# A change to a kernel

A Trainium2 kernel in Tile. Each change is traced through the code before it is run; then its result is given, and at the end why.

## The inputs

From the reference program:

~~~python
D_MODEL = 1024
BATCH = 1
SEQ = 512
DEPTH = 2
HEAD_DIM = 64
EPS = 1e-6
N_BRANCH = 3
CONV_WIDTH = D_MODEL
CONV_KERNEL = 31
RET_HEADS = 4
RET_QK_DIM = D_MODEL // RET_HEADS
RET_V_DIM = 2 * RET_QK_DIM
RET_CHUNK = 128
RET_THETA = 10000.0
ATTN_HEADS = D_MODEL // HEAD_DIM
ATTN_KV_HEADS = 4
ATTN_WINDOW = 128
ATTN_BLOCK = 128
ROPE_THETA = 500000.0
ROPE_DIM = HEAD_DIM // 4
IN_SPLITS = (
    2 * CONV_WIDTH,
    CONV_WIDTH,
    RET_HEADS * RET_QK_DIM,
    RET_HEADS * RET_QK_DIM,
    RET_HEADS * RET_V_DIM,
    RET_HEADS * RET_V_DIM,
    ATTN_HEADS * HEAD_DIM,
    ATTN_KV_HEADS * HEAD_DIM,
    ATTN_KV_HEADS * HEAD_DIM,
    ATTN_HEADS * HEAD_DIM,
    N_BRANCH * D_MODEL,
)
IN_WIDTH = sum(IN_SPLITS)
kernel_name = 'hybrid_conv_retention_swa_encoder'
_drawn_inputs = setup_inputs
def setup_inputs(seed: int = 0) -> dict:
    key = jax.random.key(seed)
    ks = jax.random.split(key, 18)
    nrm = jax.random.normal
    f32 = jnp.float32
    ret_base = jnp.log(-jnp.log1p(-(2.0 ** (-5.0 - jnp.arange(RET_HEADS, dtype=f32)))))
    return {
        'x': nrm(ks[0], (BATCH, SEQ, D_MODEL), f32),
        'norm_g': 1.0 + 0.02 * nrm(ks[1], (DEPTH, D_MODEL), f32),
        'w_in': nrm(ks[2], (DEPTH, D_MODEL, IN_WIDTH), f32) * D_MODEL ** -0.5,
        'b_gate': 0.1 * nrm(ks[3], (DEPTH, N_BRANCH * D_MODEL), f32),
        'conv_dw': nrm(ks[4], (DEPTH, CONV_KERNEL, CONV_WIDTH), f32) * CONV_KERNEL ** -0.5,
        'conv_b': 0.02 * nrm(ks[5], (DEPTH, CONV_WIDTH), f32),
        'conv_ln_g': 1.0 + 0.02 * nrm(ks[6], (DEPTH, CONV_WIDTH), f32),
        'conv_ln_b': 0.02 * nrm(ks[7], (DEPTH, CONV_WIDTH), f32),
        'ret_decay': ret_base + 0.05 * nrm(ks[8], (DEPTH, 2, RET_HEADS), f32),
        'q_norm_g': 1.0 + 0.02 * nrm(ks[9], (DEPTH, HEAD_DIM), f32),
        'k_norm_g': 1.0 + 0.02 * nrm(ks[10], (DEPTH, HEAD_DIM), f32),
        'attn_sink': 0.5 * nrm(ks[11], (DEPTH, ATTN_HEADS), f32),
        'w_conv_out': nrm(ks[12], (DEPTH, CONV_WIDTH, D_MODEL), f32) * CONV_WIDTH ** -0.5,
        'w_ret_out': nrm(ks[13], (DEPTH, RET_HEADS * RET_V_DIM, D_MODEL), f32) * (RET_HEADS * RET_V_DIM) ** -0.5,
        'w_attn_out': nrm(ks[14], (DEPTH, ATTN_HEADS * HEAD_DIM, D_MODEL), f32) * (ATTN_HEADS * HEAD_DIM) ** -0.5,
        'w_out': nrm(ks[15], (DEPTH, D_MODEL, D_MODEL), f32) * D_MODEL ** -0.5,
    }
def setup_inputs(seed=0):
    import zlib
    import numpy as np
    out = dict(_drawn_inputs(seed))
    spreads = {}
    factors = {'b_gate': 2.757,
     'conv_b': 5.323,
     'conv_ln_g': 8.0,
     'conv_ln_b': 8.0,
     'q_norm_g': 8.0,
     'k_norm_g': 8.0,
     'attn_sink': 8.0}
    for name, (base, spread) in spreads.items():
        noise = np.random.default_rng([zlib.crc32(name.encode()), seed]).standard_normal(out[name].shape)
        drawn = base * np.exp(spread * noise) if base else spread * noise
        out[name] = __import__('jax').numpy.asarray(drawn.astype(out[name].dtype))
    for name, factor in factors.items():
        out[name] = (out[name] * factor).astype(out[name].dtype)
    return out
~~~

## The kernel

This version passes the check below. Parts that the changes do not touch are left out, as marked.

~~~python
# ... lines 1 to 5 stand in the diff
import concourse.tile as tile
from concourse import mybir
from concourse.bass_utils import run_bass_kernel_spmd as _run
F32 = mybir.dt.float32
F32R = mybir.dt.float32r
AF = mybir.ActivationFunctionType
ALU = mybir.AluOpType
AX = mybir.AxisListType
PSUM = bass.MemoryType.PSUM
DEPTH, S, D, P = 2, 512, 1024, 128
NK = D // P
EPS = 1e-6
TAPS = 31
# ... lines 19 to 30 stand in the diff
    def __init__(self, a, b):
        self.t = (a, b)
    def __getitem__(self, k):
        return self.t[k // 4][:, k % 4, :]
class Builder:
    def __init__(self, tc, ctx, io):
        self.tc, self.nc, self.io = tc, tc.nc, io
        self.keys = []
        pool = lambda name, bufs, **kw: ctx.enter_context(tc.tile_pool(name=name, bufs=bufs, **kw))
        self.const = pool("const", 1)
# ... lines 41 to 45 left out
        self.whp = pool("whp", 3)
        self.wlp = pool("wlp", 3)
        self.small = pool("small", 2)
        self.psum = pool("psum", 8, space=PSUM)
        self.dram = pool("dram", 1, space=bass.MemoryType.DRAM)
# ... lines 51 to 59 stand in the diff
        return Pair(self.t8(name + "a", dt), self.t8(name + "b", dt))
    def t2(self, name, dt=F32):
        return self.mid.tile([P, S], dt, name=name, tag="t2")
    def ps(self, name):
        return self.psum.tile([P, S], F32, name=name, tag="ps")
    def load_w(self, i):
        if i < DEPTH * NSUB and i not in self.raw:
            t = self.rawp.tile([P, 1024], F32, name="wraw", tag="wraw")
            self.nc.sync.dma_start(out=t, in_=self.io["wpk"][i])
            self.raw[i] = t
    def split_w(self, i):
        if i < DEPTH * NSUB and i not in self.split:
            self.load_w(i)
            r = self.raw[i]
            wh = self.whp.tile([P, 1024], F32R, name="wh", tag="wh")
            wl = self.wlp.tile([P, 1024], F32R, name="wl", tag="wl")
            self.nc.scalar.copy(out=wh, in_=r)
            self.nc.vector.tensor_tensor(out=wl, in0=r, in1=wh.bitcast(F32), op=ALU.subtract)
            self.split[i] = (wh, wl)
    def weights(self, key):
        i = self.pos
        self.pos += 1
        self.keys.append(key)
        for j in range(i, i + 3):
            self.split_w(j)
        for j in range(i + 3, i + 6):
            self.load_w(j)
        return self.split.pop(i)
    def later(self, fn=None):
# ... lines 89 to 104 stand in the diff
        (ah, al), (bh, bl) = a, b
        self.mm(out, ah, bh, start, False)
        self.mm(out, ah, bl, False, False)
        self.mm(out, al, bh, False, stop)
    def coltile(self, col, evac):
        wh, wl = self.weights(("ct", self.l, col))
# ... lines 111 to 117 stand in the diff
        p = self.ps("pot")
        for k in range(NK):
            c = slice(k * P, (k + 1) * P)
            self.mm3(p, (wh[:, c], wl[:, c]), (src[0][k], src[1][k]), k == 0, k == NK - 1)
        self.later(lambda: evac(p))
    def tokens(self, kind, col, width, kper, evac):
        pt = [self.ps(f"ptk{t}") for t in range(4)]
        for kp in range(NK // kper):
            wh, wl = self.weights((kind, self.l, col, kp))
            for kk in range(kper):
                k = kp * kper + kk
# ... lines 129 to 135 stand in the diff
        if scale is None:
            nc.scalar.copy(out=hi, in_=src)
            nc.vector.tensor_tensor(out=lo, in0=src, in1=hi.bitcast(F32), op=ALU.subtract)
        else:
            nc.scalar.activation(out=hi, in_=src, func=AF.Copy, scale=scale)
            nc.vector.scalar_tensor_tensor(out=lo, in0=src, scalar=scale, in1=hi.bitcast(F32), op0=ALU.mult, op1=ALU.subtract)
    def token_sums(self, acc):
        p = self.ps("pss")
        for t in range(4):
            self.mm(p[:, t:t + 1], acc[:, t * P:(t + 1) * P], self.ones[:, 0:1], True, True)
        return p
    def token_rstd(self, p):
# ... lines 148 to 154 stand in the diff
            nc.vector.tensor_scalar(out=dg[:, t * P:(t + 1) * P], in0=self.ident, scalar1=r[:, t:t + 1], scalar2=None, op0=ALU.mult)
        return dg
    def spread(self, dg):
        p = self.ps("pbc")
        self.mm(p, self.ones, dg, True, True)
        return p
    def setup(self):
        nc, io = self.nc, self.io
        self.x = self.pair("x0")
        for k in range(NK):
            q = (nc.sync, nc.gpsimd)[k % 2]
            q.dma_start(out=self.x[k], in_=io["xT"][k])
        self.ones = self.const.tile([P, P], F32, name="ones")
# ... lines 168 to 174 stand in the diff
        self.ident = cst[:, K_ID:K_ID + P]
        self.mask = cst[:, K_MASK:K_MASK + 3 * P]
# ... lines 177 to 212 stand in the diff
        nc.scalar.activation(out=self.lg, in_=prm[:, O_RD:O_RD + 8], func=AF.Exp)
        nc.vector.tensor_scalar(out=self.lg[:, 0:4], in0=self.lg[:, 0:4], scalar1=-1.0, scalar2=None, op0=ALU.mult)
# ... lines 215 to 237 stand in the diff
        self.hilo(hi[:, base + 1, :], lo[:, base + 1, :], c)
    def toeplitz(self, h):
        nc = self.nc
        E = self.wide.tile([P, NTOE], F32, name="E", tag="wide")
        B = self.wide.tile([P, NTOE], F32, name="En", tag="wide")
        nc.sync.dma_start(out=E, in_=self.io["toe"][0])
        nc.sync.dma_start(out=B, in_=self.io["toe"][1])
        nc.scalar.activation(out=B, in_=B, func=AF.Copy, scale=self.lg[:, 4 + h:5 + h])
        nc.vector.scalar_tensor_tensor(out=E, in0=E, scalar=self.lg[:, h:h + 1], in1=B, op0=ALU.mult, op1=ALU.add)
        nc.scalar.activation(out=E, in_=E, func=AF.Exp)
        return E
    def conv_in(self, c):
        nc, prm = self.nc, self.prm
        hold = {}
        self.coltile(C_B + c * P, lambda p: hold.update(b=p))
        def evac(p):
# ... lines 254 to 261 stand in the diff
            w = prm[:, O_DW + c * TAPS + k:O_DW + c * TAPS + k + 1]
            if k == 0:
                nc.vector.tensor_scalar(out=self.y[c], in0=src, scalar1=w, scalar2=prm[:, O_CB + c:O_CB + c + 1], op0=ALU.mult, op1=ALU.add)
# ... lines 265 to 287 stand in the diff
            for kt in range(2):
                js = slice(j * P, (j + 1) * P)
                self.mm3(p, (qkh[:, 2 + kt, js], qkl[:, 2 + kt, js]), (qkh[:, kt, :], qkl[:, kt, :]), kt == 0, kt == 1)
            def sevac(p=p, j=j):
                pf = self.t2("pf")
                nc.vector.scalar_tensor_tensor(out=pf, in0=p, scalar=1.0 / 16.0, in1=E[:, 384 - j * P:896 - j * P], op0=ALU.mult, op1=ALU.mult)
                Ph.append(self.t2("Ph", F32R))
                Pl.append(self.t2("Pl", F32R))
                self.hilo(Ph[j], Pl[j], pf)
            old, self.pending = self.pending, sevac
            if old:
                old()
        gate = self.t8("gate")
        def gevac(p, kt):
            th = self.t2("th")
            nc.scalar.activation(out=th, in_=p, func=AF.Tanh, scale=0.5)
            nc.vector.scalar_tensor_tensor(out=gate[:, kt, :], in0=th, scalar=1.0, in1=p, op0=ALU.add, op1=ALU.mult)
# ... lines 305 to 307 left out
        mv = self.small.tile([P, 4, 2], F32, name="mv", tag="mv")
        on = self.t8("on")
        for t in range(4):
            for j in range(4):
                ts_ = slice(t * P, (t + 1) * P)
                self.mm3(pv[t], (Ph[j][:, ts_], Pl[j][:, ts_]), (vh[:, j, :], vl[:, j, :]), j == 0, j == 3)
            def pevac(t=t):
                st = self.small.tile([P, 6], F32, name="st", tag="st")
                nc.vector.bn_stats(out=st, in_=pv[t])
                nc.vector.bn_aggr(out=mv[:, t, :], in_=st)
            self.later(pevac)
        def norm():
            v = self.small.tile([P, 4], F32, name="gn_v", tag="gn_v")
            r = self.small.tile([P, 4], F32, name="gn_r", tag="gn_r")
            b = self.small.tile([P, 4], F32, name="gn_b", tag="gn_b")
            nc.vector.tensor_scalar(out=v, in0=mv[:, :, 1], scalar1=EPS, scalar2=None, op0=ALU.add)
            nc.gpsimd.tensor_tensor(out=r, in0=v, in1=self.mhalf[:, 0:4], op=ALU.pow)
# ... lines 325 to 337 stand in the diff
                nc.tensor.transpose(p[:, t * P:(t + 1) * P], on[:, t, kt * P:(kt + 1) * P], self.ident)
# ... lines 339 to 344 stand in the diff
                m = 2 * mp + mm
                p = self.ps("pro")
                for kt in range(4):
                    c = slice((mm * 4 + kt) * P, (mm * 4 + kt + 1) * P)
                    self.mm3(p, (wh[:, c], wl[:, c]), (ogh[:, kt, :], ogl[:, kt, :]), kt == 0, kt == 3)
                def oevac(p=p, m=m):
                    if h == 0:
                        nc.scalar.copy(out=self.merged[m], in_=p)
# ... lines 353 to 401 stand in the diff
            z = self.t2("z")
            th = self.t2("th")
            nc.vector.tensor_tensor(out=z, in0=y[k], in1=rb, op=ALU.mult)
            nc.vector.tensor_scalar(out=z, in0=z, scalar1=prm[:, O_LG + k:O_LG + k + 1], scalar2=prm[:, O_LB + k:O_LB + k + 1], op0=ALU.mult, op1=ALU.add)
            nc.scalar.activation(out=th, in_=z, func=AF.Tanh, scale=0.5)
            nc.vector.tensor_tensor(out=z, in0=z, in1=cg[k], op=ALU.mult)
# ... lines 408 to 416 stand in the diff
            c = O_BG + m
            nc.scalar.activation(out=th0[m], in_=p, func=AF.Tanh, scale=0.5, bias=prm[:, c:c + 1])
        def oevac(p, m):
            nc.vector.scalar_tensor_tensor(out=th0[m], in0=th0[m], scalar=1.0, in1=p, op0=ALU.add, op1=ALU.mult)
            nc.gpsimd.tensor_tensor(out=self.merged[m], in0=self.merged[m], in1=th0.pop(m), op=ALU.add)
# ... lines 422 to 427 stand in the diff
        for t in range(4):
            nc.scalar.copy(out=qn[:, 4 * t:4 * t + 4, :], in_=pt[t][:, :256].rearrange("p (h d) -> p h d", h=4))
        sq = scratch.rearrange("p a b -> p (a b)")[:, 0:1024]
        nc.scalar.activation(out=sq, in_=qn.rearrange("p a b -> p (a b)"), func=AF.Square)
        v = self.small.tile([P, 16], F32, name="qk_v", tag="qk_v")
        r = self.small.tile([P, 16], F32, name="qk_r", tag="qk_r")
        nc.vector.tensor_reduce(out=v, in_=sq.rearrange("p (a b) -> p a b", b=64), axis=AX.X, op=ALU.add)
        nc.vector.tensor_scalar(out=v, in0=v, scalar1=1.0 / 64, scalar2=EPS, op0=ALU.mult, op1=ALU.add)
        nc.gpsimd.tensor_tensor(out=r, in0=v, in1=self.mhalf, op=ALU.pow)
        nc.vector.tensor_tensor(out=qn, in0=qn, in1=r.unsqueeze(2).to_broadcast([P, 16, 64]), op=ALU.mult)
        nc.vector.tensor_tensor(out=qn, in0=qn, in1=gain.unsqueeze(1).to_broadcast([P, 16, 64]), op=ALU.mult)
        q4 = qn.rearrange("p (t h) d -> p t h d", t=4)
        uw = self.t2("rot")
# ... lines 441 to 443 left out
        nc.vector.tensor_tensor(out=u, in0=q4[:, :, :, 0:16], in1=rc, op=ALU.mult)
        for o in (0, 8):
            rs = self.rs[:, :, o:o + 8].unsqueeze(2).to_broadcast([P, 4, 4, 8])
            nc.vector.tensor_tensor(out=w[:, :, :, o:o + 8], in0=q4[:, :, :, 8 - o:16 - o], in1=rs, op=ALU.mult)
        nc.vector.tensor_tensor(out=q4[:, :, :, 0:16], in0=u, in1=w, op=ALU.add)
        return qn
    def transposes(self, stage, dst, eng):
        nc = self.nc
        st = stage.rearrange("p a b -> p (a b)").rearrange("p (a b) -> p a b", b=P)
        for t in range(4):
            p = self.ps("ptq")
            for h in range(4):
                nc.tensor.transpose(p[:, h * P:(h + 1) * P], st[:, 4 * t + h, :], self.ident)
            d = dst[:, :, t * P:(t + 1) * P]
            s = p.rearrange("p (h q) -> p h q", h=4)
            if eng == "act":
# ... lines 460 to 466 stand in the diff
        st = {}
        def kvevac(pt):
            for t in range(4):
                v = pt[t][:, 256:512].rearrange("p (g d) -> p g d", g=4)
                nc.scalar.copy(out=V[:, t, :, 0:64], in_=v)
                nc.vector.tensor_tensor(out=V[:, t, :, 64:128], in0=v, in1=V[:, t, :, 0:64].bitcast(F32), op=ALU.subtract)
            sh = self.t8("sh")
            sl = self.t8("sl")
            kn = self.qk_norm(pt, prm[:, O_KG:O_KG + 64], sh)
            dup = kn.unsqueeze(2).to_broadcast([P, 16, 2, 64])
            v4 = lambda s: s.rearrange("p a b -> p (a b)").rearrange("p (a c b) -> p a c b", c=2, b=64)
            nc.scalar.copy(out=v4(sh).bitcast(F32R), in_=dup)
            nc.vector.tensor_tensor(out=v4(sl).bitcast(F32R), in0=dup, in1=v4(sh), op=ALU.subtract)
            st["k"] = (sh, sl)
        def qevac(pt):
            sq = self.t8("stq")
            qn = self.qk_norm(pt, prm[:, O_QG:O_QG + 64], sq)
            s3 = sq.rearrange("p a b -> p (a b)").rearrange("p (a b) -> p a b", b=P)
# ... lines 485 to 521 stand in the diff
            moff = (b0 - (n - 1)) * P
            sc = self.wide.tile([P, 4, 385], F32, name="sc", tag="wide")
            m = self.small.tile([P, 4], F32, name="sm_m", tag="sm_m")
            nm = self.small.tile([P, 4], F32, name="sm_n", tag="sm_n")
            den = self.small.tile([P, 4], F32, name="sm_d", tag="sm_d")
            nc.gpsimd.tensor_copy(out=sc[:, :, w:w + 1], in_=prm[:, O_SINK + 4 * g:O_SINK + 4 * g + 4].unsqueeze(2))
            ps = []
            for h in range(4):
                p = self.ps("psa")
                lhs = qT[:, h, n * P:(n + 1) * P]
                self.mm(p[:, :w], lhs, kTh[:, g, b0 * P:b1 * P], True, False)
                self.mm(p[:, :w], lhs, kTl[:, g, b0 * P:b1 * P], False, True)
                ps.append(p)
            def soft():
                for h in range(4):
                    sk = prm[:, O_SINK + 4 * g + h:O_SINK + 4 * g + h + 1]
# ... lines 538 to 546 left out
        def C(i):
# ... lines 548 to 554 left out
            for p in pp:
                hi = self.t2("pth", F32R)
                lo = self.t2("ptl", F32R)
                self.hilo(hi, lo, p)
                pts.append((hi, lo))
        def Dv(i):
            g, n = steps[i]
            sc, b0, b1, pts = info.pop(i)
            p = self.ps("pao")
            nb = b1 - b0
            for b in range(nb):
                for q in range(2):
                    self.mm(p, V[:, b0 + b, g, :], pts[b][q], b == 0 and q == 0, b == nb - 1 and q == 1)
            def evac():
                tmp = self.t2("tmp")
                nc.scalar.copy(out=tmp[0:64, :], in_=p[64:128, :])
                pv_ = p.rearrange("p (c e q) -> p c e q", c=2, e=2)
                tv = tmp.rearrange("p (c e q) -> p c e q", c=2, e=2)
                half = og.t[g // 2][:, 2 * (g % 2):2 * (g % 2) + 2, n * P:(n + 1) * P]
                for e in range(2):
                    nc.vector.tensor_tensor(out=half[64 * e:64 * e + 64], in0=pv_[0:64, :, e, :], in1=tv[0:64, :, e, :], op=ALU.add)
                if n == 3:
# ... lines 577 to 604 stand in the diff
        og = self.og
        ogh = self.pair("ogh2", F32R)
        ogl = self.pair("ogl2", F32R)
        for k in range(8):
            self.hilo(ogh[k], ogl[k], og[k], 0.5)
        mh = self.pair("mh", F32R)
        ml = self.pair("ml", F32R)
        def oevac(p, m):
            t = self.t2("mt")
            nc.vector.scalar_tensor_tensor(out=t, in0=self.g2[m], scalar=1.0, in1=p, op0=ALU.add, op1=ALU.mult)
            nc.vector.tensor_tensor(out=t, in0=t, in1=self.merged[m], op=ALU.add)
            self.hilo(mh[m], ml[m], t, 0.5)
        for m in range(8):
            self.outtile("oa", m, (ogh, ogl), lambda p, m=m: oevac(p, m))
        self.flush()
        last = l == DEPTH - 1
        src = self.io["xT"] if l == 0 else self.xd[l - 1]
        xs = {}
        def load_x(m):
            if m < 8:
                xs[m] = self.t2("xr")
                nc.sync.dma_start(out=xs[m], in_=src[m])
        load_x(0)
# ... lines 628 to 639 stand in the diff
        self.flush()
def pack_weights(keys, w_in, w_co, w_ro, w_ao, w_o):
    out = np.empty((len(keys), P, 1024), np.float32)
    outs = {"oc": w_co, "oa": w_ao, "ow": w_o}
    for i, key in enumerate(keys):
        kind, l = key[0], key[1]
        if kind == "ct":
            b = w_in[l][:, key[2]:key[2] + P].reshape(8, P, P).transpose(1, 0, 2)
        elif kind == "xs":
            _, _, col, kp = key
            b = w_in[l][kp * 256:(kp + 1) * 256, col:col + 512].reshape(2, P, 512).transpose(1, 0, 2)
        elif kind == "q":
            _, _, col, kp = key
            b = w_in[l][kp * 512:(kp + 1) * 512, col:col + 256].reshape(4, P, 256).transpose(1, 0, 2)
        elif kind == "or":
            _, _, h, mp = key
            b = w_ro[l][h * 512:(h + 1) * 512, mp * 256:(mp + 1) * 256].reshape(4, P, 2, P).transpose(1, 2, 0, 3)
        else:
            b = outs[kind][l][:, key[2] * P:(key[2] + 1) * P].reshape(8, P, P).transpose(1, 0, 2)
        out[i] = b.reshape(P, 1024)
    return out
def pack_params(i):
    prm = np.empty((DEPTH, P, NPRM), np.float32)
# ... lines 663 to 669 stand in the diff
        prm[l, :, O_LB:O_DW] = cols(i["conv_ln_b"][l])
        prm[l, :, O_DW:O_QG] = i["conv_dw"][l].reshape(TAPS, NK, P).transpose(2, 1, 0).reshape(P, -1)
        prm[l, :, O_QG:O_KG] = rows(i["q_norm_g"][l])
        prm[l, :, O_KG:O_SINK] = rows(i["k_norm_g"][l])
# ... lines 674 to 680 stand in the diff
    def angles(theta, half):
        inv = (np.float64(theta) ** (-(np.arange(half, dtype=f) / f(half))).astype(np.float64)).astype(f)
        return pos[:, None] * inv[None, :]
    a = angles(10000.0, P)
    cst[:, K_COS:K_COS + S] = np.cos(a).T
    cst[:, K_SIN:K_SIN + S] = np.sin(a).T
    cst[:, K_ID:K_ID + P] = np.eye(P, dtype=f)
    p, c = np.arange(P)[:, None], np.arange(P)[None, :]
    cst[:, K_MASK:K_MASK + P] = np.where(c >= p, 0.0, -1e30)
    cst[:, K_MASK + 2 * P:K_MASK + 3 * P] = np.where(c <= p, 0.0, -1e30)
    a = angles(500000.0, 8).reshape(4, P, 8).transpose(1, 0, 2)
# ... lines 692 to 704 stand in the diff
        "cst": cst,
        "toe": toe,
    }
    shapes = {k: v.shape for k, v in arrays.items()}
    shapes["wpk"] = (DEPTH * NSUB, P, 1024)
    nc = bacc.Bacc("TRN2", target_bir_lowering=False, num_devices=1)
    io = {k: nc.dram_tensor(k, s, F32, kind="ExternalInput").ap() for k, s in shapes.items()}
    io["out"] = nc.dram_tensor("out", (NK, P, S), F32, kind="ExternalOutput").ap()
    with tile.TileContext(nc) as tc, ExitStack() as ctx:
        if MANUAL:
            ctx.enter_context(tc.manual_schedule())
        b = Builder(tc, ctx, io)
        b.setup()
        for l in range(DEPTH):
            b.layer(l)
    assert len(b.keys) == DEPTH * NSUB, len(b.keys)
# ... lines 721 to 723 left out
~~~

## The check

Each version is built for the chip and then run in the instruction-level simulator with its race detector on. The run must end, and the outputs must be finite and agree with the reference within bounds. A version can fail by a data race, a semaphore race, a deadlock, NaN or inf, wrong values, a read of memory that it has not written, or a refusal by the build. The simulator fills memory that was never written with NaN and refuses most reads of bytes that still belong to an earlier tile. Tile gives a tile its slot at its first write; tiles of one tag take their slots in the order in which the code first writes them, while other ready work may be reordered; a deadlock over slots is found when the kernel is built.

## Change 1, to the kernel above

~~~diff
--- before.py
+++ after.py
@@ -1,5 +1,4 @@
-from collections import deque
-from contextlib import ExitStack
+from contextlib import ExitStack, contextmanager
 import numpy as np
 import concourse.bacc as bacc
 import concourse.bass as bass
@@ -19,12 +18,15 @@
 PADW = S + TAPS - 1
 HALF_TAPS = TAPS // 2
 MANUAL = False
+TAP_OFFSET = 400
+LN_OFFSET = 0
 C_A, C_B, C_GATE = 0, 1024, 2048
 R_Q, R_K, R_V, R_GATE = 3072, 4096, 5120, 7168
 A_Q, A_K, A_GATE, G_LOGIT = 9216, 10240, 10752, 11776
-O_NG, O_BG, O_CB, O_LG, O_LB, O_DW = 0, 8, 32, 40, 48, 56
-O_QG, O_KG, O_SINK, O_RD, NPRM = 304, 368, 432, 448, 456
-K_COS, K_SIN, K_ID, K_MASK, K_RC, K_RS, NCST = 0, 512, 1024, 1152, 1536, 1600, 1664
+O_BG, O_CB, O_LG, O_LB, O_DW = 0, 24, 32, 40, 48
+O_QG, O_KG, O_SINK, O_RD, NPRM = 296, 360, 424, 440, 448
+K_COS, K_SIN, K_ID, K_MASK, K_RC, K_RS, K_NG = 0, 512, 1024, 1152, 1536, 1600, 1664
+NCST = K_NG + DEPTH * NK
 NTOE = 896
 NSUB = 156
 class Pair:
@@ -51,9 +53,7 @@
         self.raw = {}
         self.split = {}
         self.pos = 0
-        self.bg = deque()
         self.pending = None
-        self.rate = 0
     def t8(self, name, dt=F32):
         return self.big.tile([P, 4, S], dt, name=name, tag="t8")
     def pair(self, name, dt=F32):
@@ -89,16 +89,14 @@
         old, self.pending = self.pending, fn
         if old:
             old()
-        self.pump(self.rate)
     def flush(self):
         self.later()
-    def pump(self, n):
-        while n > 0 and self.bg:
-            self.bg.popleft()()
-            n -= 1
-    def drain(self):
-        while self.bg:
-            self.bg.popleft()()
+    @contextmanager
+    def background(self, offset):
+        old = self.tc.cur_priority
+        self.tc.cur_priority = old + offset
+        yield
+        self.tc.cur_priority = old
     def mm(self, out, a, b, start, stop):
         self.nc.tensor.matmul(out, lhsT=a, rhs=b, start=start, stop=stop)
     def mm3(self, out, a, b, start, stop):
@@ -111,7 +109,7 @@
         p = self.ps("pct")
         for k in range(NK):
             c = slice(k * P, (k + 1) * P)
-            self.mm3(p, (wh[:, c], wl[:, c]), (self.hh[k], self.hl[k]), k == 0, k == NK - 1)
+            self.mm3(p, (wh[:, c], wl[:, c]), (self.src[0][k], self.src[1][k]), k == 0, k == NK - 1)
         self.later(lambda: evac(p))
     def outtile(self, name, m, src, evac):
         wh, wl = self.weights((name, self.l, m))
@@ -129,7 +127,7 @@
                 c = slice(kk * width, (kk + 1) * width)
                 for t in range(4):
                     tt = slice(t * P, (t + 1) * P)
-                    self.mm3(pt[t][:, :width], (self.hh[k][:, tt], self.hl[k][:, tt]), (wh[:, c], wl[:, c]), k == 0, k == NK - 1)
+                    self.mm3(pt[t][:, :width], (self.src[0][k][:, tt], self.src[1][k][:, tt]), (wh[:, c], wl[:, c]), k == 0, k == NK - 1)
             self.later((lambda: evac(pt)) if kp == NK // kper - 1 else None)
     def hilo(self, hi, lo, src, scale=None):
         nc = self.nc
@@ -148,7 +146,7 @@
         nc = self.nc
         v = self.small.tile([P, 4], F32, name="tr_v", tag="tr_v")
         nc.vector.tensor_scalar(out=v, in0=p[:, 0:4], scalar1=1.0 / D, scalar2=EPS, op0=ALU.mult, op1=ALU.add)
-        r = self.small.tile([P, 4], F32, name="tr_r", tag="tr_r")
+        r = self.rstd = self.small.tile([P, 4], F32, name="tr_r", tag="tr_r")
         nc.gpsimd.tensor_tensor(out=r, in0=v, in1=self.mhalf[:, 0:4], op=ALU.pow)
         dg = self.t2("diag")
         for t in range(4):
@@ -168,7 +166,7 @@
         nc.vector.memset(self.ones, 1.0)
         self.mhalf = self.const.tile([P, 16], F32, name="mhalf")
         nc.vector.memset(self.mhalf, -0.5)
-        cst = self.const.tile([P, NCST], F32, name="cst")
+        cst = self.cst = self.const.tile([P, NCST], F32, name="cst")
         nc.gpsimd.dma_start(out=cst, in_=io["cst"])
         self.cos = cst[:, K_COS:K_COS + S]
         self.sin = cst[:, K_SIN:K_SIN + S]
@@ -177,36 +175,53 @@
         self.rc = cst[:, K_RC:K_RC + 64].rearrange("p (t d) -> p t d", t=4)
         self.rs = cst[:, K_RS:K_RS + 64].rearrange("p (t d) -> p t d", t=4)
         self.xd = [self.dram.tile([NK, P, S], F32, name=f"xd{l}") for l in range(DEPTH - 1)]
-        self.acc = None
+        self.new_input(0)
         for k in range(NK):
-            self.square_add(k)
-    def square_add(self, k):
-        nc = self.nc
+            self.take(k)
+    def new_input(self, l):
+        self.ng = self.cst[:, K_NG + l * NK:K_NG + (l + 1) * NK]
+        self.uh = self.pair("uh", F32R)
+        self.ul = self.pair("ul", F32R)
+        self.acc = self.t2("acc")
+    def take(self, k):
+        nc = self.nc
+        u = self.t2("u")
+        nc.vector.tensor_scalar(out=u, in0=self.x[k], scalar1=self.ng[:, k:k + 1], scalar2=None, op0=ALU.mult)
+        self.hilo(self.uh[k], self.ul[k], u)
         if k == 0:
-            self.acc = self.t2("acc")
             nc.scalar.activation(out=self.acc, in_=self.x[k], func=AF.Square)
         else:
             sq = self.t2("sq")
             nc.scalar.activation(out=sq, in_=self.x[k], func=AF.Square)
             nc.vector.tensor_tensor(out=self.acc, in0=self.acc, in1=sq, op=ALU.add)
     def layer(self, l):
-        nc = self.nc
         self.l = l
-        prm = self.prm = self.const.tile([P, NPRM], F32, name=f"prm{l}", tag="prm")
-        nc.gpsimd.dma_start(out=prm, in_=self.io["prm"][l])
+        self.prm = self.const.tile([P, NPRM], F32, name=f"prm{l}", tag="prm")
+        self.nc.gpsimd.dma_start(out=self.prm, in_=self.io["prm"][l])
         self.flush()
-        pss = self.token_sums(self.acc)
-        if l == 0:
-            for j in range(3):
-                self.split_w(j)
-        dg = self.token_rstd(pss)
+        self.merged = self.pair("merged")
+        self.head(0, first=True)
+        for h in range(1, 4):
+            self.head(h)
+        self.conv_finish()
+        self.attention()
+        self.finish()
+    def normalise(self):
+        nc = self.nc
+        dg = self.token_rstd(self.token_sums(self.acc))
         pr = self.spread(dg)
+        self.cosr = self.t2("cosr")
+        self.sinr = self.t2("sinr")
+        nc.vector.tensor_tensor(out=self.cosr, in0=self.cos, in1=pr, op=ALU.mult)
+        nc.vector.tensor_tensor(out=self.sinr, in0=self.sin, in1=pr, op=ALU.mult)
         self.hh = self.pair("hh", F32R)
         self.hl = self.pair("hl", F32R)
         for k in range(NK):
             h = self.t2("h")
-            nc.vector.scalar_tensor_tensor(out=h, in0=self.x[k], scalar=prm[:, O_NG + k:O_NG + k + 1], in1=pr, op0=ALU.mult, op1=ALU.mult)
+            nc.vector.scalar_tensor_tensor(out=h, in0=self.x[k], scalar=self.ng[:, k:k + 1], in1=pr, op0=ALU.mult, op1=ALU.mult)
             self.hilo(self.hh[k], self.hl[k], h)
+    def derive(self):
+        nc, prm = self.nc, self.prm
         nc.vector.tensor_scalar(out=prm[:, O_BG:O_BG + 24], in0=prm[:, O_BG:O_BG + 24], scalar1=0.5, scalar2=None, op0=ALU.mult)
         nc.vector.tensor_scalar(out=prm[:, O_DW:O_DW + 248], in0=prm[:, O_DW:O_DW + 248], scalar1=0.5, scalar2=None, op0=ALU.mult)
         self.lg = self.small.tile([P, 8], F32, name="lg", tag="lg")
@@ -215,23 +230,15 @@
         self.pads = self.padp.tile([P, 2, PADW], F32, name="pads", tag="pads")
         nc.gpsimd.memset(self.pads[:, :, 0:HALF_TAPS], 0.0)
         nc.gpsimd.memset(self.pads[:, :, HALF_TAPS + S:PADW], 0.0)
-        self.merged = self.pair("merged")
         self.y = self.pair("y")
-        self.rate = 5
-        for h in range(4):
-            self.head(h)
-        self.rate = 8
-        self.conv_finish()
-        self.rate = 0
-        self.attention()
-        self.finish()
-    def rotary(self, p1, p2, hi, lo, base):
+    def rotary(self, p1, p2, hi, lo, base, cs):
         nc = self.nc
         a, b, c, d = (self.t2(f"rot{i}") for i in "abcd")
-        nc.vector.tensor_tensor(out=a, in0=p1, in1=self.cos, op=ALU.mult)
-        nc.vector.tensor_tensor(out=d, in0=p1, in1=self.sin, op=ALU.mult)
-        nc.vector.tensor_tensor(out=b, in0=p2, in1=self.sin, op=ALU.mult)
-        nc.vector.tensor_tensor(out=c, in0=p2, in1=self.cos, op=ALU.mult)
+        cos, sin = cs
+        nc.vector.tensor_tensor(out=a, in0=p1, in1=cos, op=ALU.mult)
+        nc.vector.tensor_tensor(out=d, in0=p1, in1=sin, op=ALU.mult)
+        nc.vector.tensor_tensor(out=b, in0=p2, in1=sin, op=ALU.mult)
+        nc.vector.tensor_tensor(out=c, in0=p2, in1=cos, op=ALU.mult)
         nc.vector.tensor_tensor(out=a, in0=a, in1=b, op=ALU.subtract)
         nc.vector.tensor_tensor(out=c, in0=c, in1=d, op=ALU.add)
         self.hilo(hi[:, base, :], lo[:, base, :], a)
@@ -254,8 +261,10 @@
             th = self.t2("th")
             nc.scalar.activation(out=th, in_=hold["b"], func=AF.Tanh, scale=0.5)
             nc.vector.scalar_tensor_tensor(out=self.pads[:, c % 2, HALF_TAPS:HALF_TAPS + S], in0=th, scalar=1.0, in1=p, op0=ALU.add, op1=ALU.mult)
+            with self.background(TAP_OFFSET):
+                self.taps(c)
         self.coltile(C_A + c * P, evac)
-    def taps(self, cs):
+    def taps(self, c):
         nc, prm = self.nc, self.prm
         def tap(c, k):
             src = self.pads[:, c % 2, k:k + S]
@@ -265,23 +274,38 @@
             else:
                 nc.vector.scalar_tensor_tensor(out=self.y[c], in0=src, scalar=w, in1=self.y[c], op0=ALU.mult, op1=ALU.add)
         for k in range(TAPS):
-            for c in cs:
-                self.bg.append(lambda c=c, k=k: tap(c, k))
-    def head(self, h):
-        nc = self.nc
+            tap(c, k)
+    def filler(self):
+        if self.fill:
+            for f in self.fill.pop(0):
+                f()
+    def head(self, h, first=False):
+        nc = self.nc
+        if h == 0:
+            CA = self.conv_in
+            c = lambda *cs: [lambda k=k: CA(k) for k in cs]
+            self.fill = [c(0), c(1), c(2), c(3), c(4), c(5), [], c(6), c(7), [], [lambda: self.CG(0), lambda: self.CG(1)], [lambda: self.CG(2)]]
+        self.src = (self.uh, self.ul) if first else (self.hh, self.hl)
         qkh = self.t8("qkh", F32R)
         qkl = self.t8("qkl", F32R)
         hold = []
+        cs = lambda: (self.cosr, self.sinr) if first else (self.cos, self.sin)
         for base, col in ((0, R_Q), (2, R_K)):
             self.coltile(col + h * 256, lambda p: hold.append(p))
-            self.coltile(col + h * 256 + P, lambda p, base=base: self.rotary(hold.pop(), p, qkh, qkl, base))
+            if first and base == 0:
+                self.normalise()
+            self.coltile(col + h * 256 + P, lambda p, base=base: self.rotary(hold.pop(), p, qkh, qkl, base, cs()))
+        if first:
+            self.derive()
         vh = self.t8("vh", F32R)
         vl = self.t8("vl", F32R)
         def vevac(pt):
             for t in range(4):
-                self.hilo(vh[:, t, :], vl[:, t, :], pt[t])
+                self.hilo(vh[:, t, :], vl[:, t, :], pt[t], self.rstd[:, t:t + 1] if first else None)
         self.tokens("xs", R_V + h * 512, 512, 2, vevac)
+        self.src = (self.hh, self.hl)
         E = self.toeplitz(h)
+        self.filler()
         Ph, Pl = [], []
         for j in range(4):
             p = self.ps("psc")
@@ -325,13 +349,13 @@
             nc.vector.scalar_tensor_tensor(out=b, in0=mv[:, :, 0], scalar=-1.0, in1=r, op0=ALU.mult, op1=ALU.mult)
             for t in range(4):
                 nc.scalar.activation(out=on[:, t, :], in_=pv[t], func=AF.Identity, scale=r[:, t:t + 1], bias=b[:, t:t + 1])
-        self.conv_in(2 * h)
         norm()
+        self.filler()
         ogh = self.t8("ogh", F32R)
         ogl = self.t8("ogl", F32R)
-        self.conv_in(2 * h + 1)
+        if h == 3:
+            self.conv_stats()
         self.flush()
-        self.taps((2 * h, 2 * h + 1))
         for kt in range(4):
             p = self.ps("ptr")
             for t in range(4):
@@ -339,6 +363,7 @@
             og = self.t2("og")
             nc.vector.tensor_tensor(out=og, in0=p, in1=gate[:, kt, :], op=ALU.mult)
             self.hilo(ogh[:, kt, :], ogl[:, kt, :], og, 0.5)
+        self.filler()
         for mp in range(4):
             wh, wl = self.weights(("or", self.l, h, mp))
             for mm in range(2):
@@ -353,49 +378,47 @@
                     else:
                         nc.vector.tensor_tensor(out=self.merged[m], in0=self.merged[m], in1=p, op=ALU.add)
                 self.later(oevac)
-    def conv_finish(self):
-        nc, prm = self.nc, self.prm
-        y = self.y
-        cg = self.pair("cg")
-        def gevac(p, k):
+    def CG(self, k):
+        nc = self.nc
+        if k == 0:
+            self.cg = self.pair("cg")
+        cg = self.cg
+        def evac(p):
             nc.scalar.activation(out=cg[k], in_=p, func=AF.Tanh, scale=0.5)
             nc.vector.scalar_tensor_tensor(out=cg[k], in0=cg[k], scalar=1.0, in1=p, op0=ALU.add, op1=ALU.mult)
-        def g1evac(p, m):
+        self.coltile(C_GATE + k * P, evac)
+    def G1(self, m):
+        nc, prm = self.nc, self.prm
+        def evac(p):
             th = self.t2("th")
             c = O_BG + 8 + m
             nc.scalar.activation(out=th, in_=p, func=AF.Tanh, scale=0.5, bias=prm[:, c:c + 1])
             nc.vector.scalar_tensor_tensor(out=self.merged[m], in0=th, scalar=1.0, in1=self.merged[m], op0=ALU.add, op1=ALU.mult)
-        CG = lambda k: self.coltile(C_GATE + k * P, lambda p: gevac(p, k))
-        G1 = lambda m: self.coltile(G_LOGIT + D + m * P, lambda p: g1evac(p, m))
-        for k in range(5):
-            CG(k)
-        self.drain()
+        self.coltile(G_LOGIT + D + m * P, evac)
+    def conv_stats(self):
+        nc, y = self.nc, self.y
         s = self.t2("ysum")
-        nc.vector.tensor_tensor(out=s, in0=y[0], in1=y[1], op=ALU.add)
-        for k in range(2, 8):
-            nc.vector.tensor_tensor(out=s, in0=s, in1=y[k], op=ALU.add)
-        CG(5)
-        CG(6)
-        pm = self.ps("pmean")
-        self.mm(pm, self.ones, s, True, True)
         a = self.t2("vsum")
-        for k in range(8):
-            nc.vector.scalar_tensor_tensor(out=y[k], in0=pm, scalar=-1.0 / D, in1=y[k], op0=ALU.mult, op1=ALU.add)
-            if k == 0:
-                nc.scalar.activation(out=a, in_=y[k], func=AF.Square)
-            else:
-                sq = self.t2("sq")
-                nc.scalar.activation(out=sq, in_=y[k], func=AF.Square)
-                nc.vector.tensor_tensor(out=a, in0=a, in1=sq, op=ALU.add)
-        CG(7)
-        G1(0)
-        G1(1)
-        pss = self.token_sums(a)
-        dg = self.token_rstd(pss)
-        G1(2)
-        pr = self.spread(dg)
-        rb = self.t2("rb")
-        nc.scalar.copy(out=rb, in_=pr)
+        with self.background(LN_OFFSET):
+            nc.vector.tensor_tensor(out=s, in0=y[0], in1=y[1], op=ALU.add)
+            for k in range(2, 8):
+                nc.vector.tensor_tensor(out=s, in0=s, in1=y[k], op=ALU.add)
+            pm = self.ps("pmean")
+            self.mm(pm, self.ones, s, True, True)
+            for k in range(8):
+                nc.vector.scalar_tensor_tensor(out=y[k], in0=pm, scalar=-1.0 / D, in1=y[k], op0=ALU.mult, op1=ALU.add)
+                if k == 0:
+                    nc.scalar.activation(out=a, in_=y[k], func=AF.Square)
+                else:
+                    sq = self.t2("sq")
+                    nc.scalar.activation(out=sq, in_=y[k], func=AF.Square)
+                    nc.vector.tensor_tensor(out=a, in0=a, in1=sq, op=ALU.add)
+            pr = self.spread(self.token_rstd(self.token_sums(a)))
+            self.rb = self.t2("rb")
+            nc.scalar.copy(out=self.rb, in_=pr)
+    def conv_finish(self):
+        nc, prm = self.nc, self.prm
+        y, cg, rb = self.y, self.cg, self.rb
         self.ygh = self.pair("ygh", F32R)
         self.ygl = self.pair("ygl", F32R)
         def fin(k):
@@ -408,9 +431,14 @@
             nc.vector.scalar_tensor_tensor(out=z, in0=th, scalar=1.0, in1=z, op0=ALU.add, op1=ALU.mult)
             self.hilo(self.ygh[k], self.ygl[k], z, 0.25)
         for k in range(8):
+            if k < 5:
+                self.CG(3 + k)
+            elif k == 5:
+                self.flush()
             fin(k)
-            if k < 5:
-                G1(3 + k)
+        for m in range(8):
+            self.G1(m)
+        self.kv_q0()
         th0 = {}
         def g0evac(p, m):
             th0[m] = self.t2("th")
@@ -422,6 +450,8 @@
         for m in range(8):
             self.coltile(G_LOGIT + m * P, lambda p, m=m: g0evac(p, m))
             self.outtile("oc", m, (self.ygh, self.ygl), lambda p, m=m: oevac(p, m))
+            if m == 3:
+                self.k_transposes()
     def qk_norm(self, pt, gain, scratch):
         nc = self.nc
         qn = self.padp.tile([P, 16, 64], F32, name="qn", tag="pads")
@@ -460,7 +490,7 @@
                 nc.scalar.copy(out=d, in_=s)
             else:
                 nc.vector.tensor_copy(out=d, in_=s)
-    def attention(self):
+    def kv_q0(self):
         nc, prm = self.nc, self.prm
         self.V = self.t8("V", F32R)
         V = self.V.rearrange("p t (g d) -> p t g d", g=4)
@@ -485,37 +515,38 @@
             nc.scalar.copy(out=s3[:, :, 0:64].bitcast(F32R), in_=qn)
             nc.vector.tensor_tensor(out=s3[:, :, 64:128].bitcast(F32R), in0=qn, in1=s3[:, :, 0:64], op=ALU.subtract)
             st["q"] = sq
+        self.qevac = qevac
+        self.st = st
+        self.tokens("xs", A_K, 512, 2, kvevac)
+        self.Q(0)
+    def Q(self, g):
+        self.tokens("q", A_Q + g * 256, 256, 4, self.qevac)
+    def k_transposes(self):
+        self.kTh = self.t8("kTh", F32R)
+        self.transposes(self.st["k"][0], self.kTh, "act")
+        self.kTl = self.t8("kTl", F32R)
+        self.transposes(self.st["k"][1], self.kTl, "dve")
+    def attention(self):
+        nc, prm = self.nc, self.prm
+        V, st, kTh, kTl = self.V.rearrange("p t (g d) -> p t g d", g=4), self.st, self.kTh, self.kTl
+        Q = self.Q
         sg = {}
         def agevac(p, c):
             sg[c] = self.t2("sg")
             nc.scalar.activation(out=sg[c], in_=p, func=AF.Tanh, scale=0.5)
             nc.vector.scalar_tensor_tensor(out=sg[c], in0=sg[c], scalar=1.0, in1=p, op0=ALU.add, op1=ALU.mult)
-        self.g2 = None
         def g2evac(p, m):
             c = O_BG + 16 + m
             nc.scalar.activation(out=self.g2[m], in_=p, func=AF.Tanh, scale=0.5, bias=prm[:, c:c + 1])
         AG = lambda c: self.coltile(A_GATE + c * P, lambda p: agevac(p, c))
         G2 = lambda m: self.coltile(G_LOGIT + 2 * D + m * P, lambda p: g2evac(p, m))
-        Q = lambda g: self.tokens("q", A_Q + g * 256, 256, 4, qevac)
-        self.tokens("xs", A_K, 512, 2, kvevac)
-        Q(0)
         self.g2 = self.pair("g2")
-        AG(0)
-        AG(1)
-        self.flush()
-        kTh = self.t8("kTh", F32R)
-        kTl = self.t8("kTl", F32R)
-        self.transposes(st["k"][0], kTh, "act")
-        self.transposes(st["k"][1], kTl, "dve")
         self.og = self.pair("oga")
         og = self.og
         steps = [(g, n) for g in range(4) for n in range(4)]
         info = {}
         def A(i):
             g, n = steps[i]
-            if n == 0:
-                st["qT"] = self.t8("qT", F32R)
-                self.transposes(st["q"], st["qT"], "act")
             qT = st["qT"]
             b0, b1 = max(0, n - 1), min(4, n + 2)
             w = (b1 - b0) * P
@@ -577,28 +608,31 @@
                     for c in (2 * g, 2 * g + 1):
                         nc.gpsimd.tensor_tensor(out=og[c], in0=og[c], in1=sg.pop(c), op=ALU.mult)
             return evac
-        fill = {}
-        for g in range(4):
-            if g < 3:
-                fill[4 * g] = [lambda g=g: G2(2 * g)]
-                fill[4 * g + 1] = [lambda g=g: Q(g + 1)]
-                fill[4 * g + 2] = [lambda g=g: AG(2 * g + 2)]
-                fill[4 * g + 3] = [lambda g=g: AG(2 * g + 3), lambda g=g: G2(2 * g + 1)]
-            else:
-                fill[4 * g + 2] = [lambda: G2(6)]
-                fill[4 * g + 3] = [lambda: G2(7)]
+        def T():
+            st["qT"] = self.t8("qT", F32R)
+            self.transposes(st["q"], st["qT"], "act")
+        ag = lambda c: lambda: AG(c)
+        g2 = lambda c: lambda: G2(c)
+        q = lambda g: lambda: Q(g)
+        fill = [[ag(0)], [q(1)], [ag(1)], [g2(0)], [ag(2)], [q(2)], [ag(3)], [g2(1)], [ag(4), g2(2)], [q(3)], [ag(5)], [g2(3)],
+                [ag(6)], [ag(7)], [g2(4)], [g2(5)], [g2(6)]]
+        T()
         for i in range(17):
             soft = A(i) if i < 16 else None
             if i > 0:
                 C(i - 1)
             if soft:
                 soft()
-            for f in fill.get(i, []):
+            if i % 4 == 3 and i < 15:
+                self.flush()
+                T()
+            for f in fill[i]:
                 f()
             if i > 0:
                 e = Dv(i - 1)
                 self.flush()
                 e()
+        G2(7)
         self.flush()
     def finish(self):
         nc, l = self.nc, self.l
@@ -628,12 +662,13 @@
         load_x(1)
         if not last:
             self.x = self.pair("xn")
+            self.new_input(l + 1)
         def wevac(p, m):
             dst = xs[m] if last else self.x[m]
             nc.vector.tensor_tensor(out=dst, in0=xs.pop(m), in1=p, op=ALU.add)
             nc.gpsimd.dma_start(out=(self.io["out"] if last else self.xd[l])[m], in_=dst)
             if not last:
-                self.square_add(m)
+                self.take(m)
         for m in range(8):
             load_x(m + 2)
             self.outtile("ow", m, (mh, ml), lambda p, m=m: wevac(p, m))
@@ -663,7 +698,6 @@
     cols = lambda a: a.reshape(-1, P).T
     rows = lambda a: np.broadcast_to(a.reshape(1, -1), (P, a.size))
     for l in range(DEPTH):
-        prm[l, :, O_NG:O_BG] = cols(i["norm_g"][l])
         prm[l, :, O_BG:O_CB] = cols(i["b_gate"][l])
         prm[l, :, O_CB:O_LG] = cols(i["conv_b"][l])
         prm[l, :, O_LG:O_LB] = cols(i["conv_ln_g"][l])
@@ -674,7 +708,7 @@
         prm[l, :, O_SINK:O_RD] = rows(i["attn_sink"][l])
         prm[l, :, O_RD:NPRM] = rows(i["ret_decay"][l])
     return prm
-def shape_constants():
+def constants(norm_g):
     f = np.float32
     cst = np.zeros((P, NCST), f)
     pos = np.arange(S, dtype=f)
@@ -692,13 +726,14 @@
     cs, sn = np.cos(a), np.sin(a)
     cst[:, K_RC:K_RC + 64] = np.concatenate([cs, cs], 2).reshape(P, 64)
     cst[:, K_RS:K_RS + 64] = np.concatenate([-sn, sn], 2).reshape(P, 64)
+    cst[:, K_NG:] = norm_g.reshape(-1, P).T
     d = np.arange(NTOE, dtype=f)[None, :] - np.arange(P, dtype=f)[:, None] - f(384)
     toe = np.stack([np.maximum(d, 0), np.minimum(d, 0)]).astype(f)
     return cst, toe
 def kernel(x, norm_g, w_in, b_gate, conv_dw, conv_b, conv_ln_g, conv_ln_b, ret_decay,
            q_norm_g, k_norm_g, attn_sink, w_conv_out, w_ret_out, w_attn_out, w_out):
     arr = {k: np.asarray(v) for k, v in locals().items()}
-    cst, toe = shape_constants()
+    cst, toe = constants(arr["norm_g"])
     arrays = {
         "xT": np.ascontiguousarray(arr["x"][0].T).reshape(NK, P, S),
         "prm": pack_params(arr),
~~~

### Trace

1. The diff, in order.
- Imports, `TAP_OFFSET`/`LN_OFFSET`, and `prm` columns shifted by 8 (`NPRM` 448); `K_NG` joins `cst`.
- The `bg` queue, `pump` and `drain` go; `background` sets `tc.cur_priority`.
- `coltile` and `tokens` read `self.src`. `token_rstd` keeps `self.rstd` (tag `tr_r`).
- `new_input`/`take` build `uh`, `ul` (t8) and `acc` (t2). `layer` is reordered; `normalise` and `derive` are split out; `rotary` takes `cs`.
- `conv_in`'s evac issues `taps(c)` directly. `head` gains `first`, the `fill` list and three `filler()` calls.
- Around `norm()` in `head`, `self.conv_in(2 * h)` goes, `filler()` comes after, and `conv_stats` is added in head 3.
- `CG`, `G1`, `conv_stats`, `conv_finish`, `kv_q0`, `Q`, `k_transposes` and `attention` are regrouped. `finish` calls `new_input` and `take`.
- `pack_params` drops `norm_g`; `constants` stores it in `cst`.

2. Parameter columns. `O_BG` 0 to 24, `O_CB` 24, `O_LG` 32, `O_LB` 40, `O_DW` 48, plus 248 gives 296 = `O_QG`, then 360, 424, 440, 448. `K_NG` is 1664 and 16 columns follow. `norm_g.reshape(-1, P).T` is [128, 16], with layer l at columns 8l to 8l+7, which matches `self.ng`. This closes.

3. Are the factored scales right in head 0? `uh`/`ul` hold x·g without the token factor. For q and k, `cosr = cos * pr` and `sinr = sin * pr` restore it, since `spread` leaves r[n] in every row. For v, `pt[t]` has tokens on partitions, and `token_sums` also puts token tile t's sums on partitions in column t, so `self.rstd[:, t:t + 1]` fits. The operands are legal: ScalarE takes a [P,1] scale, and the VectorE subtract has one PSUM tensor input (`src`). The next `token_rstd` write comes in head 3.

4. Does `rotary` see `cosr` and `hold` in time? Coltile Q1 leaves its append pending. `normalise()` makes no `later` call and sets `self.cosr`. Coltile Q2 runs the append; coltile K1 runs the Q rotary, whose `hold.pop()` and `cs()` are evaluated then. The K rotary runs at the first `later` in `tokens`. Closed.

5. Are all weights consumed? Twelve fill entries meet 4 heads × 3 fillers: conv channels 0 to 7, then CG(0) to CG(2). `conv_finish` issues CG(3) to CG(7) and G1(0) to G1(7). The attention list has 17 entries: AG 0 to 7, Q 1 to 3, G2 0 to 6, then `G2(7)`. `kv_q0` does `A_K` and Q(0). The same 156 tiles are consumed, and the keys follow trace order.

6. Attention order. Q(1) is issued at i=1; `flush()` and `T()` run at i=3 after A(3), and A(4) uses the new `qT`. Q(2)/T at 5/7 and Q(3)/T at 9/11 follow the same pattern. `sg` 0 and 1 are popped at i=4 after AG at 0 and 2; 6 and 7 are popped at i=16 after AG at 12 and 13. `st["k"]` is set when Q(0)'s first `later` runs `kvevac`, well before m==3. Closed.

7. The removed `conv_in(2 * h)` needs a list of what it carried. `later` is `old, self.pending = self.pending, fn`, then `if old: old()`: each call emits the previous evacuation, and the newest stays unemitted. The removed call's first `coltile` ended in such a `later`, standing just before `norm()`.
The loop by hand, `for t in range(4)` ending in `self.later(pevac)`:
- t=0: stores pevac0 and emits what was pending before.
- t=1: stores pevac1 and emits pevac0, writing `mv[:, 0, :]`.
- t=2: emits pevac1, writing `mv[:, 1, :]`.
- t=3: emits pevac2, writing `mv[:, 2, :]`; pevac3 is now pending.
In the old code `conv_in` then emitted pevac3, writing `mv[:, 3, :]`, before `norm()`.

8. Does anything in the new code emit pevac3 before `norm()`? After the loop stand only `def norm():`, its body, and the call `norm()`. The body has `nc.vector.tensor_scalar(out=v, in0=mv[:, :, 1], ...)`, a gpsimd pow, a `scalar_tensor_tensor` and four activations, with no `later` or `flush`. The new `self.filler()` comes after `norm()`, and its coltile is the first to run pevac3. So the read of `mv[:, :, 1]` covers column t=3, whose `bn_aggr` is traced later.

9. Could Tile's reordering save it? Tile derives dependencies from trace order. The later write of `mv[:, 3, :]` becomes a write after read, so it is held behind the read on every schedule.

10. What do the bytes hold in layer 0, head 0? `mv` has its own tag in `small` with 2 buffers, and this is its first tile. Only t=0..2 have been written, so elements 6 and 7 of each partition are memory never written. The simulator has NaN there, and `in0=mv[:, :, 1]` is the first instruction to read it. From there r[:, 3], b[:, 3] and `on[:, 3, :]` would all be NaN.

11. Remaining places, briefly. `conv_stats` reads `y` after every tap has been traced: channel 7's A tile is issued in the last filler of head 2, and head 3's first `later` emits its evac with taps. `pads` parity c%2 is guarded by tracked write-after-read. The t8 peak comes to about 15 live tiles around `kTh`/`kTl`, the count the old attention loop also held; the pool's size is in omitted lines. In `conv_finish`, `fin(0)` to `fin(7)` need `cg[k]`: CG(3) emits the pending evac before `fin(0)`, CG(3+k) emits cg[2+k], and the flush at k=5 emits cg[7]. That closes.

12. Weighing. The only certain fault is the read of `mv[:, 3, 1]` before pevac3 is emitted. It occurs in the first head on every schedule, ahead of any output. Tile orders the accesses, so it is no race, and nothing waits in a circle. The NaN is a consequence of an unwritten read, so the forecast names the read itself; a report as NaN is the nearest alternative.

Verdict before the run: it reads memory that it has not written, or goes out of bounds (chance of passing: 3 in 100).

### Result

The version read memory that it had not written, or went out of bounds.

~~~text
RuntimeError: Attempt to read data for sbuf tensor mv_832 (id: 137) accessed memory that's partially uninitialized
~~~

## Trying a fix

Steps 7, 8 and 10 already found this fault: `mv_832` is head 0's `mv` tile, partially uninitialized because pevac3 is still pending when `norm()` reads `mv[:, :, 1]`. A repair must emit pevac3 first; a flush directly before `norm()` does that in every head and keeps the filler behind it.

~~~diff
--- before.py
+++ after.py
@@ -350,4 +350,5 @@
             for t in range(4):
                 nc.scalar.activation(out=on[:, t, :], in_=pv[t], func=AF.Identity, scale=r[:, t:t + 1], bias=b[:, t:t + 1])
+        self.flush()
         norm()
         self.filler()
~~~

`self.flush()` emits pevac3, so all four columns of `mv` are written before the read. It leaves nothing pending, and the following `later` accepts that. No tile is added, and the four `pv` banks are released by `norm()` as before. The remaining risk is a fault the early stop hid: wrong values in the regrouped phases, where the trace found none. Chance of passing: 85 in 100.

The patched version passed the check.

The run confirms that the uninitialized read is gone, and that no wrong value stood behind it under this check; the patched version was not run on a chip. The patch cures the fault: it adds no order beyond what the read needs and gives up no part of the change. The other place to mend is the call order: `self.filler()` before `norm()` would also emit the closure, as its list entry is non-empty in every head.

## Why change 1 failed

The deciding rule comes from the code of `later`: the queue is one deep, so the newest closure runs only at the next `later` or `flush`, or at the same swap of `self.pending` written out, as in the score loop.

A chip would be harmed as well (not run): the code would normalise the last 128 tokens of each head with whatever bytes `mv` held.

The trace in hindsight. The forecast was right. Steps 7 to 10 decided it.

Step 11 has two false details. "head 3's first `later` emits its evac with taps" is wrong: channel 7's filler in head 2 precedes the `or` loop, so head 2's first `self.later(oevac)` emits it. "CG(3+k) emits cg[2+k]" fails at k = 0: the `or` loop of head 3 has already emitted cg[2], and CG(3) emits the last `oevac`. It holds for k = 1 to 4. Neither touches the finding.

The "about 15 live tiles" is an estimate against a pool size in left-out lines; the pass of the patched version shows that the pool suffices, not that the count is right.

To carry over. When a change moves or removes a call from code whose evacuations are deferred by one step, check which closure that call used to emit, and whether anything still emits it before the first read of what it writes.
